# A change to a kernel

A Trainium2 kernel in Tile. Each change is traced through the code before it is run; then its result is given, and at the end why.

## The reference

~~~python
import math
import jax, jax.numpy as jnp
from jax import lax
import numpy as np
D_MODEL = 2048
BATCH = 1
SEQ = 512
DEPTH = 2
N_A_LAYERS = DEPTH // 2
N_B_LAYERS = DEPTH - N_A_LAYERS
S5_WIDTH = D_MODEL
S5_GROUP = 16
S5_GROUPS = S5_WIDTH // S5_GROUP
S5_STATE = 64
DT_MIN = 1e-3
DT_MAX = 1e-1
FOX_HEAD_DIM = 128
FOX_HEADS = D_MODEL // FOX_HEAD_DIM
FOX_WIDTH = FOX_HEADS * FOX_HEAD_DIM
Q_BLOCK = 128
RMS_EPS = 1e-6
NEG_INF = -1e30
kernel_name = "yoco_s5_fox_hybrid"
F32 = jnp.float32
def rmsnorm(x, g):
    xf = x.astype(F32)
    y = xf * lax.rsqrt(jnp.mean(xf * xf, axis=-1, keepdims=True) + RMS_EPS)
    return (y * g.astype(F32)).astype(x.dtype)
def s5_ssm(u, a_re, a_im, log_dt, b_re, b_im, c_re, c_im, d_skip):
    bsz, seq, _ = u.shape
    uf = u.astype(F32).reshape(bsz, seq, S5_GROUPS, S5_GROUP)
    dt = jnp.exp(log_dt.astype(F32))[:, None]
    ar = a_re.astype(F32)
    ai = a_im.astype(F32)
    mag = jnp.exp(ar * dt)
    abar_re = mag * jnp.cos(ai * dt)
    abar_im = mag * jnp.sin(ai * dt)
    den = ar * ar + ai * ai
    nr = abar_re - 1.0
    coef_re = (nr * ar + abar_im * ai) / den
    coef_im = (abar_im * ar - nr * ai) / den
    bu_re = jnp.einsum('bsgc,gpc->bsgp', uf, b_re.astype(F32))
    bu_im = jnp.einsum('bsgc,gpc->bsgp', uf, b_im.astype(F32))
    x_re = coef_re * bu_re - coef_im * bu_im
    x_im = coef_re * bu_im + coef_im * bu_re
    shape_a = (1, seq, S5_GROUPS, S5_STATE)
    a_seq_re = jnp.broadcast_to(abar_re, shape_a)
    a_seq_im = jnp.broadcast_to(abar_im, shape_a)
    def combine(left, right):
        a1r, a1i, b1r, b1i = left
        a2r, a2i, b2r, b2i = right
        return (a2r * a1r - a2i * a1i,
                a2r * a1i + a2i * a1r,
                a2r * b1r - a2i * b1i + b2r,
                a2r * b1i + a2i * b1r + b2i)
    _, _, h_re, h_im = lax.associative_scan(combine, (a_seq_re, a_seq_im, x_re, x_im), axis=1)
    y = (jnp.einsum('bsgp,gcp->bsgc', h_re, c_re.astype(F32))
         - jnp.einsum('bsgp,gcp->bsgc', h_im, c_im.astype(F32)))
    y = y + d_skip.astype(F32).reshape(S5_GROUPS, S5_GROUP) * uf
    return y.reshape(bsz, seq, S5_WIDTH)
def s5_layer(h, g_pre, g_post, w_in, a_re, a_im, log_dt, b_re, b_im, c_re, c_im, d_skip, w_glu, b_glu, w_out):
    xn = rmsnorm(h, g_pre)
    uz = xn @ w_in
    u, z = jnp.split(uz, 2, axis=-1)
    y = s5_ssm(u, a_re, a_im, log_dt, b_re, b_im, c_re, c_im, d_skip)
    y = jax.nn.gelu(y)
    y = y * jax.nn.sigmoid(y @ w_glu.astype(F32) + b_glu.astype(F32))
    y = y.astype(h.dtype) * jax.nn.silu(z)
    return h + rmsnorm(y @ w_out, g_post)
def shared_kv(h, g_kv, w_kv, b_f):
    bsz, seq, _ = h.shape
    kvf = rmsnorm(h, g_kv) @ w_kv
    k = kvf[..., :FOX_WIDTH]
    v = kvf[..., FOX_WIDTH:2 * FOX_WIDTH]
    f_logit = kvf[..., 2 * FOX_WIDTH:]
    k = k.reshape(bsz, seq, FOX_HEADS, FOX_HEAD_DIM).transpose(0, 2, 1, 3)
    v = v.reshape(bsz, seq, FOX_HEADS, FOX_HEAD_DIM).transpose(0, 2, 1, 3)
    log_f = jax.nn.log_sigmoid(f_logit.astype(F32) + b_f.astype(F32))
    cum = jnp.cumsum(log_f, axis=1).transpose(0, 2, 1)
    return k, v, cum
def fox_attention(q, k, v, cum):
    bsz, nh, seq, dh = q.shape
    nblk = seq // Q_BLOCK
    qb = q.reshape(bsz, nh, nblk, Q_BLOCK, dh).transpose(2, 0, 1, 3, 4)
    cb = cum.reshape(bsz, nh, nblk, Q_BLOCK).transpose(2, 0, 1, 3)
    kpos = jnp.arange(seq)
    scale = dh ** -0.5
    def block(args):
        q_i, c_i, i = args
        s = jnp.einsum('bhqd,bhkd->bhqk', q_i, k, preferred_element_type=F32) * scale
        s = s + c_i[..., :, None] - cum[:, :, None, :]
        qpos = i * Q_BLOCK + jnp.arange(Q_BLOCK)
        s = jnp.where(kpos[None, :] <= qpos[:, None], s, NEG_INF)
        p = jax.nn.softmax(s, axis=-1)
        return jnp.einsum('bhqk,bhkd->bhqd', p.astype(v.dtype), v)
    o = lax.map(block, (qb, cb, jnp.arange(nblk)))
    return o.transpose(1, 2, 0, 3, 4).reshape(bsz, nh, seq, dh)
def fox_layer(h, g_pre, g_post, w_in, w_out, k, v, cum):
    bsz, seq, _ = h.shape
    qz = rmsnorm(h, g_pre) @ w_in
    q, z = jnp.split(qz, 2, axis=-1)
    q = q.reshape(bsz, seq, FOX_HEADS, FOX_HEAD_DIM).transpose(0, 2, 1, 3)
    o = fox_attention(q, k, v, cum)
    o = o.transpose(0, 2, 1, 3).reshape(bsz, seq, FOX_WIDTH)
    o = o.astype(h.dtype) * jax.nn.silu(z)
    return h + rmsnorm(o @ w_out, g_post)
def setup_inputs(seed: int = 0) -> dict:
    key = jax.random.key(seed)
    ks = jax.random.split(key, 24)
    nrm = lambda k, shp, s: jax.random.normal(k, shp, F32) * s
    n = jnp.arange(S5_STATE, dtype=F32)
    a_re = -0.5 + nrm(ks[4], (N_A_LAYERS, S5_GROUPS, S5_STATE), 0.01)
    a_im = math.pi * n + nrm(ks[5], (N_A_LAYERS, S5_GROUPS, S5_STATE), 0.01)
    log_dt = jax.random.uniform(ks[6], (N_A_LAYERS, S5_GROUPS), F32, math.log(DT_MIN), math.log(DT_MAX))
    return {
        "x": nrm(ks[0], (BATCH, SEQ, D_MODEL), 1.0),
        "norm_pre": 1.0 + nrm(ks[1], (DEPTH, D_MODEL), 0.02),
        "norm_post": 1.0 + nrm(ks[2], (DEPTH, D_MODEL), 0.02),
        "s5_w_in": nrm(ks[3], (N_A_LAYERS, D_MODEL, 2 * S5_WIDTH), D_MODEL ** -0.5),
        "s5_a_re": a_re,
        "s5_a_im": a_im,
        "s5_log_dt": log_dt,
        "s5_b_re": nrm(ks[7], (N_A_LAYERS, S5_GROUPS, S5_STATE, S5_GROUP), (2 * S5_GROUP) ** -0.5),
        "s5_b_im": nrm(ks[8], (N_A_LAYERS, S5_GROUPS, S5_STATE, S5_GROUP), (2 * S5_GROUP) ** -0.5),
        "s5_c_re": nrm(ks[9], (N_A_LAYERS, S5_GROUPS, S5_GROUP, S5_STATE), S5_STATE ** -0.5),
        "s5_c_im": nrm(ks[10], (N_A_LAYERS, S5_GROUPS, S5_GROUP, S5_STATE), S5_STATE ** -0.5),
        "s5_d": nrm(ks[11], (N_A_LAYERS, S5_WIDTH), 1.0),
        "s5_w_glu": nrm(ks[12], (N_A_LAYERS, S5_WIDTH, S5_WIDTH), S5_WIDTH ** -0.5),
        "s5_b_glu": nrm(ks[13], (N_A_LAYERS, S5_WIDTH), 0.01),
        "s5_w_out": nrm(ks[14], (N_A_LAYERS, S5_WIDTH, D_MODEL), S5_WIDTH ** -0.5),
        "kv_norm": 1.0 + nrm(ks[15], (D_MODEL,), 0.02),
        "kv_w": nrm(ks[16], (D_MODEL, 2 * FOX_WIDTH + FOX_HEADS), D_MODEL ** -0.5),
        "kv_b_f": jax.random.uniform(ks[17], (FOX_HEADS,), F32, 2.0, 7.0),
        "fox_w_in": nrm(ks[18], (N_B_LAYERS, D_MODEL, 2 * FOX_WIDTH), D_MODEL ** -0.5),
        "fox_w_out": nrm(ks[19], (N_B_LAYERS, FOX_WIDTH, D_MODEL), FOX_WIDTH ** -0.5),
    }
def reference(x, norm_pre, norm_post, s5_w_in, s5_a_re, s5_a_im, s5_log_dt, s5_b_re, s5_b_im,
              s5_c_re, s5_c_im, s5_d, s5_w_glu, s5_b_glu, s5_w_out, kv_norm, kv_w, kv_b_f,
              fox_w_in, fox_w_out):
    h = x
    k = v = cum = None
    for layer in range(DEPTH):
        if layer < N_A_LAYERS:
            i = layer
            h = s5_layer(h, norm_pre[layer], norm_post[layer], s5_w_in[i], s5_a_re[i], s5_a_im[i],
                         s5_log_dt[i], s5_b_re[i], s5_b_im[i], s5_c_re[i], s5_c_im[i], s5_d[i],
                         s5_w_glu[i], s5_b_glu[i], s5_w_out[i])
        else:
            if layer == N_A_LAYERS:
                k, v, cum = shared_kv(h, kv_norm, kv_w, kv_b_f)
            j = layer - N_A_LAYERS
            h = fox_layer(h, norm_pre[layer], norm_post[layer], fox_w_in[j], fox_w_out[j], k, v, cum)
    return h
_drawn_inputs = setup_inputs
def setup_inputs(seed=0):
    import zlib
    import numpy as np
    out = dict(_drawn_inputs(seed))
    spreads = {}
    factors = {'s5_a_re': 8.0, 's5_b_glu': 8.0, 'kv_norm': 3.721}
    for name, (base, spread) in spreads.items():
        noise = np.random.default_rng([zlib.crc32(name.encode()), seed]).standard_normal(out[name].shape)
        drawn = base * np.exp(spread * noise) if base else spread * noise
        out[name] = __import__('jax').numpy.asarray(drawn.astype(out[name].dtype))
    for name, factor in factors.items():
        out[name] = (out[name] * factor).astype(out[name].dtype)
    return out
~~~

## The kernel

This version passes the check below. Parts that the changes do not touch are left out, as marked.

~~~python
import math
from contextlib import ExitStack
import numpy as np
import concourse.bass as bass
import concourse.bacc as bacc
import concourse.tile as tile
from concourse import mybir
from concourse.bass_utils import run_bass_kernel_spmd
F32 = mybir.dt.float32
F32R = mybir.dt.float32r
I32 = mybir.dt.int32
AF = mybir.ActivationFunctionType
ALU = mybir.AluOpType
AX = mybir.AxisListType
PSUM = bass.MemoryType.PSUM
DRAM = bass.MemoryType.DRAM
P = 128
S = 512
NQ = 4
CL = 8
NC = S // CL
EPS = 1e-6
MAGIC = 12582912.0
GELU_C = math.sqrt(2.0 / math.pi)
def _series(f, lo, hi, n):
    t = np.cos((2 * np.arange(400) + 1) * np.pi / 800)
    z = 0.5 * (hi - lo) * t + 0.5 * (hi + lo)
    a = np.stack([z ** (i + 1) for i in range(n)], 1)
    sc = np.abs(a).max(0)
    c = np.linalg.lstsq(a / sc, f(z) - 1.0, rcond=None)[0] / sc
    return [float(v) for v in c]
def _f_exp(z):
    return np.exp(z)
def _f_sin(z):
    r = np.sqrt(np.maximum(z, 1e-30))
    return np.sin(r) / r
def _f_cos(z):
    return np.cos(np.sqrt(np.maximum(z, 0)))
def _f_atanh(z):
    r = np.sqrt(np.maximum(z, 1e-30))
    return np.arctanh(r) / r
EXP_C = [1.0, 0.5, 1.0 / 6, 1.0 / 24, 1.0 / 120, 1.0 / 720, 1.0 / 5040]
SIN_C = _series(_f_sin, 0.0, (math.pi / 2) ** 2 * 1.01, 6)
COS_C = _series(_f_cos, 0.0, (math.pi / 2) ** 2 * 1.01, 6)
ATH_C = _series(_f_atanh, 0.0, 1.0 / 9, 7)
# ... lines 46 to 50 left out
class Kern:
    def __init__(self, tc, ctx, D):
        self.tc, self.ctx, self.nc = tc, ctx, tc.nc
        self.D, self.K, self.wb = D, D // P, 2
    def tt(self, out, a, b, op):
        self.nc.vector.tensor_tensor(out, a, b, op=op)
    def stt(self, out, a, s, b, op0, op1):
        self.nc.vector.scalar_tensor_tensor(out, a, s, b, op0=op0, op1=op1)
    def ts(self, out, a, s1, op0, s2=None, op1=None):
        if op1 is None:
            self.nc.vector.tensor_scalar(out, a, s1, None, op0=op0)
        else:
            self.nc.vector.tensor_scalar(out, a, s1, s2, op0=op0, op1=op1)
    def act(self, out, in_, f=AF.Copy, **kw):
        self.nc.scalar.activation(out, in_, f, **kw)
    def horner(self, q, z, cs):
        self.ts(q, z, cs[-1], ALU.mult)
        for c in reversed(cs[:-1]):
            self.stt(q, q, c, z, ALU.add, ALU.mult)
    def exp_acc(self, out, x, t, n, r, q):
        self.ts(x, x, -87.0, ALU.max, 88.0, ALU.min)
        self.ts(t, x, 1.0 / math.log(2.0), ALU.mult, MAGIC, ALU.add)
        self.ts(n, t, MAGIC, ALU.subtract)
        self.stt(r, n, -LN2_HI, x, ALU.mult, ALU.add)
        self.stt(r, n, -LN2_LO, r, ALU.mult, ALU.add)
        self.ts(t, t, 127.0, ALU.add)
        self.ts(n.bitcast(I32), t.bitcast(I32), 23, ALU.logical_shift_left)
        self.horner(q, r, EXP_C)
        self.stt(out, q, 1.0, n, ALU.add, ALU.mult)
# ... lines 80 to 93 left out
    def cmul(self, o_re, o_im, a_re, a_im, b_re, b_im, t1, t2, eng=None):
        e = eng or self.nc.vector
        e.tensor_tensor(t1, a_re, b_re, op=ALU.mult)
        e.tensor_tensor(t2, a_im, b_im, op=ALU.mult)
        e.tensor_tensor(o_re, t1, t2, op=ALU.subtract)
        e.tensor_tensor(t1, a_re, b_im, op=ALU.mult)
        e.tensor_tensor(t2, a_im, b_re, op=ALU.mult)
        e.tensor_tensor(o_im, t1, t2, op=ALU.add)
    def csq_unit(self, o_re, o_im, a_re, a_im, t):
        self.stt(o_im, a_re, 2.0, a_im, ALU.mult, ALU.mult)
        self.stt(t, a_im, -2.0, a_im, ALU.mult, ALU.mult)
        self.ts(o_re, t, 1.0, ALU.add)
    def bank(self, tag="b", name="bank"):
        return self.pp.tile([P, S], F32, tag=tag, name=name, bufs=(3 if tag == "proj" else 5))
    def piece(self, src, scale=None, pool=None, urgent=True, eng=None):
# ... lines 109 to 111 left out
        with self.tc.high_priority() if urgent else ExitStack():
            raw = self.wp.tile(shp, F32, tag="wraw", name="wraw", bufs=4)
# ... lines 114 to 116 left out
            hi = wp.tile(shp, F32R, tag=f"whi{n}", name="whi", bufs=2)
            lo = wp.tile(shp, F32R, tag=f"wlo{n}", name="wlo", bufs=2)
# ... lines 119 to 121 left out
    def stream(self, items, urgent=True):
        self.items, self.ready = list(items), []
        self.ahead(urgent)
    def ahead(self, urgent=True):
        if self.items and len(self.ready) < 1:
            key, w, scale, *eng = self.items.pop(0)
            hk = (8 * P + 64) // w.shape[-1]
            hk = max(n for n in range(1, min(hk, self.K) + 1) if self.K % n == 0)
            pcs = [self.piece(w[:, k:k + hk, :], None if scale is None else scale[:, k:k + hk], None, urgent, *eng)
                   for k in range(0, self.K, hk)]
            self.ready.append((key, pcs))
    def mm3(self, ps, hi, lo, xh, xl, k):
        mm = self.nc.tensor.matmul
        mm(ps, lhsT=hi, rhs=xh, start=(k == 0), stop=False)
        mm(ps, lhsT=lo, rhs=xh, start=False, stop=False)
        mm(ps, lhsT=hi, rhs=xl, start=False, stop=(k == self.K - 1))
    def proj(self, key, xh, xl, parts=None):
        nc, K = self.nc, self.K
# ... lines 140 to 143 left out
        for t0, t1, before in parts or [(0, S, None)]:
# ... lines 145 to 153 left out
        nc, K = self.nc, self.K
# ... lines 155 to 168 left out
    def tok_stage(self, w, g, xh, xl, slot, done, then=None):
        nc, K, D = self.nc, self.K, self.D
        nb = S // P
        gb = self.tp.tile([P, D], F32, tag="gb", name="gb")
        nc.sync.dma_start(gb, bass.AP(g.tensor, g.offset, [[0, P], [1, D]]))
        W = min(S, D)
        nch = D // W
        parts = [(c, 0, W) for c in range(nch - 1)] + [(nch - 1, 0, W // 2), (nch - 1, W // 2, W // 2)]
        ss = [self.cp.tile([P, 1, len(parts)], F32, tag=f"ss{b}", name="ss", bufs=2) for b in range(nb)]
# ... lines 178 to 181 left out
        def mm(ps, b, k, hi, lo):
            bs = slice(b * P, (b + 1) * P)
            nc.tensor.matmul(ps, lhsT=xh[k][:, bs], rhs=hi, start=(k == 0), stop=False)
            nc.tensor.matmul(ps, lhsT=xh[k][:, bs], rhs=lo, start=False, stop=False)
            nc.tensor.matmul(ps, lhsT=xl[k][:, bs], rhs=hi, start=False, stop=(k == K - 1))
        def evac(n, b, ps):
            c, f0, fw = parts[n]
            o = og[c, b][:, f0:f0 + fw]
            junk = self.tp.tile([P, fw], F32, tag="junk", name="junk", bufs=2)
            self.act(junk, ps, AF.Square, accum_out=ss[b][:, 0, n:n + 1])
            self.tt(o, ps, gb[:, c * W + f0:c * W + f0 + fw], ALU.mult)
# ... lines 193 to 218 left out
    def resid(self, b, c, out, o, r, x, last=(3,)):
        if c % 2 if b < S // P - 1 else c in last:
            self.act(o, o, AF.Copy, scale=r)
            self.nc.gpsimd.tensor_tensor(out, o, x, op=ALU.add)
        else:
            self.stt(out, o, r, x, ALU.mult, ALU.add)
    def split(self, src, hi, lo):
        self.act(hi, src)
        self.tt(lo, src, hi, ALU.subtract)
    def rsqrt(self, ss, scale, out_scale=1.0):
        nb = ss.shape[1]
        m = self.cp.tile([P, 4, nb], F32, tag=f"rs_m{nb}", name="rs_m", bufs=2)
# ... lines 231 to 248 left out
    def rows(self, r, out, pool, tag):
        nc = self.nc
        nb = S // P
        rb = pool.tile([P, nb, P], F32, tag=tag, name="rs_b", bufs=2 if tag == "ev" else 1)
        nc.vector.tensor_copy(rb, r.unsqueeze(2).to_broadcast([P, nb, P]))
        ps = self.bank(name="rows")
        for b in range(nb):
            nc.tensor.matmul(ps[:, b * P:(b + 1) * P], lhsT=rb[:, b, :], rhs=self.ident, start=True, stop=True)
        self.act(out, ps)
    def ssm_params(self, i):
        nc, NG = self.nc, self.NG
        sp = self.sp
        A, E, R, CO = self.AP, self.E, self.R, self.CO
        s1 = sp.tile([P, 16, NG], F32, tag="Bt", name="scr1")
        s2 = sp.tile([P, 17, NG], F32, tag="tmp", name="scr2")
        s3 = sp.tile([P, 15, NG], F32, tag="BT", name="scr3")
# ... lines 265 to 293 left out
        def pw(o, a, b, n_=1):
            bb = [A[:, c, :, b:b + 1] for c in (0, 1)]
            if n_ > 1:
                bb = [v.to_broadcast([P, NG, n_]) for v in bb]
            self.cmul(A[:, 0, :, o:o + n_], A[:, 1, :, o:o + n_], A[:, 0, :, a:a + n_], A[:, 1, :, a:a + n_],
                      bb[0], bb[1], w1[:, :, :n_], w2[:, :, :n_])
# ... lines 300 to 313 left out
                  for x in (2, 8))
        e = lambda b: (c[:, :, :, b], si[:, :, :, b])
        self.csq_unit(*e(2), *e(1), g)
        self.csq_unit(*e(4), *e(2), g)
        self.cmul(*e(3), *e(1), *e(2), w3[:, :, :, 0], w4[:, :, :, 0])
        b4 = [v.unsqueeze(3).to_broadcast([P, NG, 2, 3]) for v in e(4)]
        self.cmul(*e(slice(5, 8)), *e(slice(1, 4)), *b4, w3, w4)
        self.ts(E[:, :, 1, 0], E[:, :, 1, 2], -1.0, ALU.mult)
    def ssm_group(self, i, q0, nq):
        nc, sp = self.nc, self.sp
        bc = [P, nq, 32]
        B4 = self.B4 = sp.tile([P, nq, 3, 16], F32, tag="B4", name="B4")
        Ca = sp.tile([P, nq, 16, 2], F32, tag="Ca", name="Ca")
        Cb = sp.tile([P, nq, 16, 2], F32, tag="Cb", name="Cb")
        self.C4 = [v.rearrange("p q c s -> p q (c s)") for v in (Ca, Cb)]
        braw = sp.tile([P, nq, 3, 16], F32, tag="braw", name="braw")
        nc.sync.dma_start(braw[:, :, 1:3], i["ssm_b"][:, q0:q0 + nq])
        nc.sync.dma_start(Ca, i["ssm_c"][:, q0:q0 + nq])
        self.act(braw[:, :, 0], braw[:, :, 2], scale=-1.0)
        co = lambda c: self.CO[:, c, q0:q0 + nq].unsqueeze(2).to_broadcast(bc)
        two = lambda v, s: v[:, :, s:s + 2].rearrange("p q s c -> p q (s c)")
        t = sp.tile(bc, F32, tag="tmp", name="gt")
        self.tt(two(B4, 1), two(braw, 1), co(0), ALU.mult)
        self.tt(t, two(braw, 0), co(1), ALU.mult)
        self.tt(two(B4, 1), two(B4, 1), t, ALU.add)
        self.act(B4[:, :, 0], B4[:, :, 2], scale=-1.0)
        self.act(Cb, Ca[:, :, :, ::-1], scale=-1.0)
        self.act(Ca[:, :, :, 1], Ca[:, :, :, 1], scale=-1.0)
    def ssm_tables(self, i, j):
        nc, sp = self.nc, self.sp
        if j % 4 == 0:
            self.ssm_group(i, NQ * j, min(4 * NQ, self.NG - NQ * j))
        ql = NQ * (j % 4)
        qs = slice(NQ * j, NQ * j + NQ)
        T = {}
        rot = T["rot"] = sp.tile([P, NQ, 3, NC], F32, tag="rot", name="rot")
        rv = rot[:, :, 1:3].rearrange("p q s (a b) -> p q (s a) b", b=8)
        bc = [P, NQ, 16, 8]
        e8 = lambda s: self.E[:, qs, 1, s:s + 2].rearrange("p q s a -> p q (s a)").unsqueeze(3).to_broadcast(bc)
        e1 = lambda s: self.E[:, qs, 0, 1 + s].unsqueeze(2).to_broadcast(bc)
        t = sp.tile(bc, F32, tag="tmp", name="rt")
        self.tt(rv, e8(1), e1(0), ALU.mult)
        self.tt(t, e8(0), e1(1), ALU.mult)
        self.tt(rv, rv, t, ALU.add)
        self.act(rot[:, :, 0], rot[:, :, 2], scale=-1.0)
        dec = T["dec"] = self.dec[j % 2]
        self.act(dec[:, :, :, 1:], self.R[:, qs].unsqueeze(2).unsqueeze(3).to_broadcast([P, NQ, 2, NC - 1]))
        Bt = sp.tile([P, NQ, 2, 16, CL], F32, tag="Bt", name="Bt")
        bv = Bt.rearrange("p q s c t -> p q (s c) t")
        bc = [P, NQ, 32, CL]
        pw = lambda c: self.AP[:, c, qs, 0:CL].unsqueeze(2).to_broadcast(bc)
        vv = lambda s: self.B4[:, ql:ql + NQ, s:s + 2].rearrange("p q s c -> p q (s c)").unsqueeze(3).to_broadcast(bc)
        t = sp.tile(bc, F32, tag="tmp", name="btt")
        self.tt(bv, pw(0), vv(1), ALU.mult)
        self.tt(t, pw(1), vv(0), ALU.mult)
        self.tt(bv, bv, t, ALU.add)
        BT = T["BT"] = sp.tile([P, NQ, 2, P], F32, tag="BT", name="BT")
        for q0 in range(0, NQ, 2):
            bps = self.bank(name="btps").rearrange("p (q c g) -> p q c g", q=2, c=2)
            for q in range(2):
                for c in range(2):
                    nc.tensor.transpose(bps[:, q, c, :], Bt[:, q0 + q, c].rearrange("p c t -> p (c t)"), self.ident)
            self.act(BT[:, q0:q0 + 2], bps)
        return T
    def ssm_kernel(self, j, T):
        nc, sp = self.nc, self.sp
        ql = NQ * (j % 4)
        qs = slice(NQ * j, NQ * j + NQ)
        Et = T["E"] = sp.tile([P, NQ, CL + 1, 16, 2], F32, tag="Et", name="Et", bufs=2)
        ev = Et.rearrange("p q t c s -> p q t (c s)")
        bc = [P, NQ, CL + 1, 32]
        pe = lambda c: self.AP[:, c, qs, :].unsqueeze(3).to_broadcast(bc)
        ve = lambda s: self.C4[s][:, ql:ql + NQ].unsqueeze(2).to_broadcast(bc)
        t = sp.tile(bc, F32, tag="tmp", name="ett")
        self.tt(ev, pe(0), ve(0), ALU.mult)
        self.tt(t, pe(1), ve(1), ALU.mult)
        self.tt(ev, ev, t, ALU.add)
        bb = self.bb[j % 2]
        for h in range(2):
            ph = slice(64 * h, 64 * h + 64)
            self.act(bb[ph, :, :, h, :], self.B4[ph, ql:ql + NQ, 1:3])
        kps = self.bank(name="kps")[:, :P]
        for q in range(NQ):
            for c in range(2):
                nc.tensor.matmul(kps[32 * q:32 * q + 32, :], lhsT=bb[:, q, c].rearrange("p g c -> p (g c)"),
                                 rhs=Et[:, q, 0:CL, :, c].rearrange("p t c -> p (t c)"),
                                 start=(c == 0), stop=(c == 1))
        kt = self.ktp[j % 2]
        self.stt(kt[:, 112:P], self.eye16, self.vec["d"][:, j:j + 1], kps[:, :16], ALU.mult, ALU.add)
        self.act(kt[:, P:240], kps[:, 16:])
        kd = self.dp.tile([8, 16, 240], F32, tag="kd", name="kd", bufs=2)
        nc.sync.dma_start(kd.rearrange("g c n -> (g c) n"), kt)
        M = T["M"] = sp.tile([P, 8, P], F32, tag="M", name="M", bufs=2)
        for g in range(8):
            s = kd[g]
            nc.sync.dma_start(M[:, g, :], bass.AP(s.tensor, s.offset, [[240, 16], [16, 8], [1, P]]))
    def ssm_u(self, j, ps):
        nc, sp = self.nc, self.sp
        u = sp.tile([P, CL, NC], F32, tag="u", name="u", bufs=2)
        self.tt(u.rearrange("p t k -> p k t"), ps.rearrange("p (k t) -> p k t", t=CL),
                self.rstd.rearrange("p (k t) -> p k t", t=CL), ALU.mult)
        ub = self.dp.tile([16, CL, 8, NC], F32, tag="ub", name="ub", bufs=2)
        for t in range(CL):
            nc.sync.dma_start(ub[:, CL - 1 - t].rearrange("c g k -> g c k"), u[:, t, :])
        U = sp.tile([P, 8, NC], F32, tag="U", name="U", bufs=3)
        nc.sync.dma_start(U, ub.rearrange("c t g k -> (c t) g k"))
        return U
    def ssm_scan(self, j, U, T):
        nc, sp = self.nc, self.sp
        xps = [self.bank(name="xps").rearrange("p (q g k) -> p q g k", q=NQ, g=2) for _ in range(2)]
        for c in range(2):
            for q in range(NQ):
                nc.tensor.matmul(xps[c][:, q].rearrange("p g k -> p (g k)"), lhsT=T["BT"][:, q, c, :],
                                 rhs=U[:, 2 * q:2 * q + 2, :].rearrange("p g k -> p (g k)"), start=True, stop=True)
        X = sp.tile([P, NQ, 2, NC], F32, tag="X", name="X")
        for h in range(2):
            ph = slice(64 * h, 64 * h + 64)
            for c in range(2):
                self.act(X[ph, :, c], xps[c][ph, :, h, :])
        rot = T["rot"]
        bc = [P, NQ, 2, NC]
        c_ = rot[:, :, 1:2].to_broadcast(bc)
        t = sp.tile(bc, F32, tag="rt2", name="zt")
        Z = sp.tile(bc, F32, tag="Z", name="Z")
        self.tt(t, rot[:, :, ::-2], X[:, :, ::-1], ALU.mult)
        self.tt(Z, X, c_, ALU.mult)
        self.tt(Z, Z, t, ALU.add)
        G = sp.tile(bc, F32, tag="X", name="G")
        fl = lambda v: v.rearrange("p q c k -> p (q c k)")
        nc.vector.tensor_tensor_scan(fl(G), fl(T["dec"]), fl(Z), 0.0, op0=ALU.mult, op1=ALU.add)
        t = sp.tile(bc, F32, tag="rt2", name="ht")
        W = sp.tile(bc, F32, tag="Z", name="hw")
        self.tt(t, rot[:, :, ::2], G[:, :, ::-1], ALU.mult)
        self.tt(W, G, c_, ALU.mult)
        self.tt(W, W, t, ALU.add)
        H = self.Hbd
        for h in range(2):
            ph = slice(64 * h, 64 * h + 64)
            self.act(H[ph, :, :, h, 1:], W[ph, :, :, :NC - 1])
    def ssm_y(self, j, U, T):
        nc, sp = self.nc, self.sp
        yps = self.bank(name="yps").rearrange("p (g k) -> p g k", k=NC)
        H, Et, M = self.Hbd, T["E"], T["M"]
        for q in range(NQ):
            o = yps[:, 2 * q:2 * q + 2, :].rearrange("p g k -> p (g k)")
            for c in range(2):
                nc.tensor.matmul(o, lhsT=Et[:, q, 1:CL + 1, :, c].rearrange("p t c -> p (t c)"),
                                 rhs=H[:, q, c].rearrange("p g k -> p (g k)"), start=(c == 0), stop=False)
            for g in range(2):
                nc.tensor.matmul(yps[:, 2 * q + g, :], lhsT=M[:, 2 * q + g, :], rhs=U[:, 2 * q + g, :],
                                 start=False, stop=(g == 1))
        a = sp.tile([P, 8, NC], F32, tag="ga", name="ga")
        th = sp.tile([P, 8, NC], F32, tag="gt", name="gt")
        g_ = sp.tile([P, 8, NC], F32, tag="gy", name="gy", bufs=2)
        self.act(a, yps, AF.Square)
        self.act(a, a, AF.Copy, scale=0.044715, bias=1.0)
        self.tt(a, yps, a, ALU.mult)
        self.act(th, a, AF.Tanh, scale=GELU_C)
        self.stt(g_, th, 1.0, yps, ALU.add, ALU.mult)
        for g in range(8):
            nc.sync.dma_start(self.y_d[j][g].rearrange("c t k -> t c k"), g_[:, g, :])
    def silu2(self, out, z):
        self.act(out, z, AF.Tanh, scale=0.5)
        self.stt(out, out, 1.0, z, ALU.add, ALU.mult)
    def setup(self, i):
        nc, K, tc = self.nc, self.K, self.tc
        op = lambda name, **kw: self.ctx.enter_context(tc.tile_pool(name=name, bufs=1, **kw))
        cp = self.cp = op("const")
        self.wp = op("w")
        self.ap_ = op("acts")
        self.dp = op("dram", space=DRAM)
        self.pp = op("psum", space=PSUM)
        names = ["pre0", "pre1", "kv", "d", "b"]
        vecs = cp.tile([P, len(names), K], F32, name="vecs")
        nc.gpsimd.dma_start(vecs, i["vecs"])
        self.ident = cp.tile([P, P], F32, name="ident")
        nc.gpsimd.dma_start(self.ident, i["c_ident"])
        self.eye16 = cp.tile([P, 16], F32, name="eye16")
        nc.gpsimd.dma_start(self.eye16, i["c_eye16"])
        self.vec = {n: vecs[:, x, :] for x, n in enumerate(names)}
        self.rstd = cp.tile([P, S], F32, name="rstd")
        self.y_d = [self.dp.tile([8, 16, CL, NC], F32, name=f"y_d{k}") for k in range(K)]
        self.z_d = [self.dp.tile([P, S], F32, name=f"z_d{k}") for k in range(K)]
        self.h_d = [self.dp.tile([P, K * P], F32, name=f"h_d{b}") for b in range(S // P)]
    def act_tile(self, which, k, dt=F32R):
        return self.ap_.tile([P, S], dt, tag=f"{which}{k}", name=f"{which}{k}")
    def load(self, src, name):
        t = self.tp.tile([P, S], F32, tag="ld", name=name, bufs=3)
        self.nc.sync.dma_start(t, src)
        return t
    def order_a(self):
        K = self.K
        n0 = max(1, K // 4)
        n1 = max(1, K // 5)
        seq = [("z", j) for j in range(max(1, n0 - 1))]
        seq += [("u", j) for j in range(min(2, K))]
        z = n0
        seq += [("z", j) for j in range(max(1, n0 - 1), n0)]
        seq += [("tab", 0), ("ker", 0)]
        for s in range(K):
            seq.append(("scan", s))
            if s + 2 < K:
                seq.append(("u", s + 2))
            elif z < K:
                seq.append(("z", z))
                z += 1
            seq.append(("y", s))
            if s + 1 < K:
                seq.append(("tab", s + 1))
            while z < K - n1 and (z - n0) < (K - n0 - n1) * (s + 1) / K:
                seq.append(("z", z))
                z += 1
            if s + 1 < K:
                seq.append(("ker", s + 1))
        return seq + [("z", j) for j in range(z, K)]
    def phase_a(self, i):
        nc, K, tc = self.nc, self.K, self.tc
        self.NG = NQ * K
        with ExitStack() as ctx:
            sp = self.sp = ctx.enter_context(tc.tile_pool(name="ssm", bufs=1))
            self.AP = sp.tile([P, 2, self.NG, CL + 1], F32, name="apow")
            self.E = sp.tile([P, self.NG, 2, 3, 8], F32, name="phasors")
            self.R = sp.tile([P, self.NG], F32, name="rdec")
            self.CO = sp.tile([P, 3, self.NG], F32, name="coef")
            seq = self.order_a()
            ws = [((c, j), i["w_in"][j + (K if c == "z" else 0)], None) for c, j in seq if c in "uz"]
            xin = [("ga", 1), ("gt", 1), ("X", 1), ("Z", 1), ("rt2", 1), ("gy", 2), ("gy", 2),
                   ("u", 2), ("u", 2), ("U", 3), ("U", 3), ("U", 3), ("zt", 2), ("zt", 2)]
            zero = sp.tile([P, S], F32, tag="BT", name="zero")
            nc.vector.memset(zero, 0.0)
            warm = self.bank(name="warm")
            for _ in range(3):
                nc.tensor.matmul(warm, lhsT=zero[:, :P], rhs=zero, start=True, stop=True)
            hk = min(8, K)
            q4 = min(4, K)
            two, xh, xl = [[], []], [], []
            hl = {}
            def w_part(n, k0):
                if k0 % hk == 0:
                    shp = [P, hk, P]
                    raw = self.wp.tile(shp, F32, tag="wraw", name="wraw", bufs=4)
                    p2, th, tl, b = (self.wp, "whi", "wlo", 2) if k0 == 0 else (sp, "M", "Et", 2)
                    hl[n] = (raw, p2.tile(shp, F32R, tag=th, name="whi", bufs=b),
                             p2.tile(shp, F32R, tag=tl, name="wlo", bufs=b))
                    two[n].append(hl[n][1:])
                r, h, l = (v[:, k0 % hk:k0 % hk + q4] for v in hl[n])
                nc.sync.dma_start(r, ws[n][1][:, k0:k0 + q4, :])
                self.act(h, r)
                self.tt(l, r, h, ALU.subtract)
            def x_part(k):
                tg, nb_ = xin[k % len(xin)]
                x = sp.tile([P, S], F32, tag=tg, name="xin", bufs=nb_)
                nc.sync.dma_start(x, i["xT"][k])
                h, l = self.act_tile("ah", k), self.act_tile("al", k)
                g = self.vec["pre0"][:, k:k + 1]
                self.act(h, x, AF.Copy, scale=g)
                self.stt(l, x, g, h, ALU.mult, ALU.subtract)
                xh.append(h)
                xl.append(l)
            for k in range(0, K, q4):
                w_part(0, k)
                x_part(k)
                x_part(k + 1)
                w_part(1, k)
                for k_ in range(k + 2, k + q4):
                    x_part(k_)
            self.weng = nc.sync
            self.stream(ws[2:], urgent=False)
            self.weng = nc.gpsimd
            first = [self.bank("proj", "proj") for _ in range(2)]
            for k in range(K):
                for ps, pcs in zip(first, two):
                    hi, lo = pcs[k // hk]
                    self.mm3(ps, hi[:, k % hk, :], lo[:, k % hk, :], xh[k], xl[k], k)
            self.dec = [sp.tile([P, NQ, 2, NC], F32, name=f"dec{b}") for b in range(2)]
            self.bb = [sp.tile([P, NQ, 2, 2, 16], F32, name=f"bb{b}") for b in range(2)]
            self.ktp = [sp.tile([P, 240], F32, name=f"ktp{b}") for b in range(2)]
            self.Hbd = sp.tile([P, NQ, 2, 2, NC], F32, name="hbd")
            for t in self.dec + self.bb + self.ktp + [self.Hbd]:
                nc.gpsimd.memset(t, 0.0)
            T, U = {}, {}
            for n, (c, j) in enumerate(seq):
                if n < 2:
                    ps = first[n]
                elif c in "zu":
                    ps = self.proj((c, j), xh, xl)
                if n == 0:
                    nch = self.D // S if self.D > S else 1
                    wd = self.D // nch
                    ss = self.cp.tile([P, S // P, nch], F32, tag="ss", name="ss0", bufs=2)
                    for b in range(S // P):
                        for q in range(nch):
                            tg, nb_ = (("gy", 2), ("u", 2), ("U", 3))[(b * nch + q) % 3]
                            x = sp.tile([P, wd], F32, tag=tg, name="xs", bufs=nb_)
                            nc.sync.dma_start(x, i["x"][b * P:(b + 1) * P, q * wd:(q + 1) * wd])
                            self.act(x, x, AF.Square, accum_out=ss[:, b, q:q + 1])
                    with tc.high_priority():
                        rstd = self.rsqrt(ss, 1.0 / self.D)
                if (c, j) == ("z", K - 1):
                    self.z_last = ps
                elif c == "z":
                    z = sp.tile([P, S], F32, tag="zt", name="zt", bufs=2)
                    self.act(z, ps)
                    (nc.sync if n < 2 else nc.scalar).dma_start(self.z_d[j], z)
                elif c == "u":
                    if j == 0:
                        self.rows(rstd, self.rstd, sp, "ga")
                    U[j] = self.ssm_u(j, ps)
                elif c == "tab":
                    T[j] = self.ssm_tables(i, j)
                elif c == "ker":
                    self.ssm_kernel(j, T[j])
                elif c == "scan":
                    self.ssm_scan(j, U[j], T[j])
                elif c == "y":
                    self.ssm_y(j, U[j], T[j])
                if n == 0:
                    self.ssm_params(i)
    def load_y(self, i, pool):
        nc, K = self.nc, self.K
        yh, yl, pcs = [], [], []
        nat = lambda v: v.rearrange("p (k t) -> p t k", t=CL)
        tk = lambda v: v.rearrange("p (t k) -> p t k", t=CL)
        ys = [pool.tile([P, S], F32, name=f"yld{k}") for k in range(K)]
        for k, y in enumerate(ys):
            nc.sync.dma_start(y, self.y_flat(k))
        hk = min(8, K)
        for k, y in enumerate(ys):
            if k % hk == 0:
                pcs.append(self.piece(i["w_glu"][0][:, k:k + hk, :], urgent=False))
            h, l = self.act_tile("ah", k), self.act_tile("al", k)
            self.act(nat(h), tk(y))
            self.tt(nat(l), tk(y), nat(h), ALU.subtract)
            yh.append(h)
            yl.append(l)
            if k == hk - 1:
                z = pool.tile([P, S], F32, name="z_last")
                self.act(z, self.z_last)
                nc.scalar.dma_start(self.z_d[K - 1], z)
        self.stream([(("g", f), i["w_glu"][f], None) for f in range(1, K)])
        self.ready.insert(0, (("g", 0), pcs))
        return yh, yl
    def y_flat(self, k):
        return self.y_d[k].rearrange("g c t k -> (g c) (t k)")
    def phase_b(self, i, yh, yl):
        nc, K, tp = self.nc, self.K, self.tp
        nat = lambda v: v.rearrange("p (k t) -> p t k", t=CL)
        tk = lambda v: v.rearrange("p (t k) -> p t k", t=CL)
        hb = self.cp.tile([P, K], F32, name="hb")
        self.ts(hb, self.vec["b"], 0.5, ALU.mult)
        for f in range(K):
            z = self.load(self.z_d[f], "zld")
            y = self.load(self.y_flat(f), "yld2")
            t1 = tp.tile([P, S], F32, tag="t1", name="gth", bufs=2)
            self.tt(z, z, self.rstd, ALU.mult)
            self.act(t1, z, AF.Tanh, scale=0.5)
            self.stt(z, t1, 1.0, z, ALU.add, ALU.mult)
            self.tt(nat(z), nat(z), tk(y), ALU.mult)
            ps = self.proj(("g", f), yh, yl)
            th = tp.tile([P, S], F32, tag="t1", name="gth", bufs=2)
            self.act(th, ps, AF.Tanh, scale=0.25, bias=hb[:, f:f + 1])
            self.stt(th, th, 1.0, z, ALU.add, ALU.mult)
            self.split(th, self.BH[:, f], self.BL[:, f])
    def phase_c(self, i):
        nc, K, D, tp = self.nc, self.K, self.D, self.tp
        BH, BL = self.BH, self.BL
        nb = S // P
        W = min(S, D)
        nch, nf = D // W, W // P
        xs = {}
        for b in range(nb):
            for c in range(nch):
                x = xs[c, b] = self.act_tile("ah", nb * c + b, F32)[:, :W]
                nc.sync.dma_start(x, i["x"][b * P:(b + 1) * P, c * W:(c + 1) * W])
        ss2 = self.cp.tile([P, nb, nch], F32, tag="ss", name="ss2", bufs=2)
        hs = {}
        def done(b, og, ss):
            with self.tc.high_priority():
                r = self.rsqrt(ss, 1.0 / (64.0 * D), 0.125)
                for c in range(nch):
                    self.resid(b, c, og[c], og[c], r, xs[c, b], ())
                    hs[c, b] = og[c]
            for c in range(nch):
                nc.gpsimd.dma_start(self.h_d[b][:, c * W:(c + 1) * W], og[c])
        def then(b):
            for c in range(nch):
                ps = self.bank("b" if c % 2 else "proj", "hT")[:, :W].rearrange("p (f t) -> p f t", t=P)
                for f in range(nf):
                    nc.tensor.transpose(ps[:, f], hs[c, b][:, f * P:(f + 1) * P], self.ident)
                o = (slice(None), slice(c * nf, (c + 1) * nf), slice(b * P, (b + 1) * P))
                self.split(ps, BH[o], BL[o])
            for c in range(nch):
                junk = tp.tile([P, W], F32, tag="junk", name="junk", bufs=2)
                self.act(junk, hs[c, b], AF.Square, accum_out=ss2[:, b, c:c + 1])
        slot = lambda n: self.act_tile("al", n, F32)[:, :W]
        self.tok_stage(i["w_out"], i["g_post0"], self.bh, self.bl, slot, done, then)
        items = self.items_d(i)
        self.stream([w + (nc.gpsimd,) for w in items])
        t2 = (nb - 2) * P
        self.ps0 = self.proj(("k", 0), self.bh, self.bl,
                             [(0, t2, None), (t2, S, lambda: (then(nb - 2), then(nb - 1)))])
        self.rcol = self.rsqrt(ss2, 1.0 / D)
    def order_d(self):
        K = self.K
        out = []
        for h in range(K):
            if h % 2 == 0:
                steps = "ktqovszt" if h else "kvqzs"
            elif h == K - 1:
                steps = "qkoszo" if h > 1 else "qtkoszo"
            else:
                steps = "koqzs" if h > 1 else "ktqozs"
            out += [(c, h) for c in steps]
        return out
    def items_d(self, i):
        K = self.K
        kv, g1 = self.vec["kv"], self.vec["pre1"]
        src = {"k": lambda h: (i["kv_k"][h], kv), "q": lambda h: (i["w_fox"][h], g1),
               "v": lambda h: (i["kv_v"][h // 2 - 1] if h else i["kv_vf"], kv), "z": lambda h: (i["w_fox"][K + h], g1)}
        return [((c, h),) + src[c](h) for c, h in self.order_d() if c in src]
    def forget(self, i, ps):
        nc, cp, K = self.nc, self.cp, self.K
# ... lines 736 to 740 left out
        self.mask = cp.tile([P, P], F32, name="mask")
# ... lines 742 to 759 left out
    def cumulate(self, tri, ones, lf, row):
        nc, cp, K = self.nc, self.cp, self.K
# ... lines 762 to 768 left out
        self.cq = cp.tile(shp, F32, name="cq")
# ... lines 770 to 774 left out
        self.c_d = self.dp.tile([16, S], F32, name="c_d")
        nc.sync.dma_start(self.c_d, row)
    def gates(self, h):
        nc, ap = self.nc, self.atp
        nb = S // P
        src = self.c_d[h]
        B = ap.tile([P, nb, P], F32, tag="ck", name="ck")
        nc.sync.dma_start(B.rearrange("p b k -> p (b k)"), bass.AP(src.tensor, src.offset, [[0, P], [1, S]]))
        Bm = ap.tile([P, nb, P], F32, tag="ckm", name="ckm")
        nc.gpsimd.tensor_tensor(Bm, B, self.mask.unsqueeze(1).to_broadcast([P, nb, P]), op=ALU.add)
        return B.rearrange("p b k -> p (b k)"), Bm
    def scores(self, h, kh, kl, qh, ql):
# ... lines 787 to 790 left out
        st = ap.tile([P, 3, nb], F32, tag="sst", name="sst", bufs=2)
        for b in range(nb):
# ... lines 793 to 798 left out
            with self.tc.high_priority():
# ... lines 800 to 803 left out
                p = ap.tile([P, w], F32, tag=f"P{b}", name=f"P{b}")
# ... lines 805 to 808 left out
                self.ts(p, p, rs, ALU.mult)
            Ps.append(p)
        return Ps
    def transp(self, Ps):
# ... lines 813 to 815 left out
        for k in range(nb):
# ... lines 817 to 820 left out
            h = ap.tile([P, n], F32R, tag=f"PTh{k}", name=f"PTh{k}")
            l = ap.tile([P, n], F32R, tag=f"PTl{k}", name=f"PTl{k}")
            self.split(tp[:, :n], h, l)
            out.append((h, l))
        return out
    def pv(self, h, PT, vh, vl, silz):
# ... lines 827 to 836 left out
        t = self.atp.tile([P, S], F32, tag="ev", name="oz", bufs=2)
# ... lines 838 to 841 left out
    def phase_d(self, i):
        nc, K, tc = self.nc, self.K, self.tc
        hh, hl, cp = self.bh, self.bl, self.cp
        oh, ol = [], []
        with ExitStack() as ctx:
            ap = self.atp = ctx.enter_context(tc.tile_pool(name="att", bufs=1, reuse_waits="tile"))
            def pair(ps, tag, s):
                e = ap.tile([P, S], F32, tag="ev", name=f"{tag}e", bufs=2)
                self.stt(e, ps, s, self.rstd, ALU.mult, ALU.mult)
                a = ap.tile([P, S], F32R, tag=f"{tag}h", name=f"{tag}h")
                b = ap.tile([P, S], F32R, tag=f"{tag}l", name=f"{tag}l")
                self.split(e, a, b)
                return a, b
            nb = S // P
            st = {}
            def step_t():
                st["PT"] = self.transp(st["Ps"])
            def halves(between):
                return [(0, S // 2, None), (S // 2, S, between)]
            for c, h in self.order_d():
# ... lines 862 to 866 left out
                elif c == "v":
                    vh = ap.tile([P, nb, 2 * P], F32R, tag="vh", name="vh")
                    vl = ap.tile([P, nb, 2 * P], F32R, tag="vl", name="vl")
# ... lines 870 to 879 left out
                elif c == "z":
                    ps = self.proj((c, h), hh, hl, halves(step_t) if h == K - 1 else
                                   halves(lambda: self.cumulate(*gates)) if h == 0 else None)
                    z = ap.tile([P, S], F32, tag="ev", name="ze", bufs=2)
                    sz = ap.tile([P, S], F32, tag="sz", name="sz")
# ... lines 885 to 890 left out
                else:
                    a, b = self.pv(len(oh), st["PT"], vh, vl, sz)
                    oh.append(a)
                    ol.append(b)
        return oh, ol
    def phase_e(self, i, out, oh, ol):
        nc, D = self.nc, self.D
        nb = S // P
        W = min(S, D)
        nch = D // W
        hs = {}
        hb, ob = (self.bp.tile([P, D // P * S], F32, tag=t, name=t + "e") for t in ("BH", "BL"))
# ... lines 903 to 907 left out
        def done(b, og, ss):
            r = self.rsqrt(ss, 1.0 / (4.0 * D), 0.5)
            for c in range(nch):
                h = hs[c, b]
                self.resid(b, c, h, og[c], r, h)
                nc.sync.dma_start(out[b * P:(b + 1) * P, c * W:(c + 1) * W], h)
        self.tok_stage(i["w_fo"], i["g_post1"], oh, ol, lambda n: flat(ob, n), done)
    def run(self, i, out):
# ... lines 916 to 919 left out
        pool = lambda c, n: c.enter_context(tc.tile_pool(name=n, bufs=1, reuse_waits="tile"))
# ... lines 921 to 923 left out
        self.BH, self.BL = (self.bp.tile([P, self.K, S], F32R, tag=n, name=n) for n in ("BH", "BL"))
# ... lines 925 to 936 left out
def layouts(inp):
    g = {k: np.ascontiguousarray(np.asarray(v)) for k, v in inp.items()}
    D = g["x"].shape[-1]
    K = D // P
    c = np.ascontiguousarray
    def wt(w, n=P):
        return c(w.reshape(K, P, -1, n).transpose(2, 1, 0, 3))
    def wc(w):
        return c(w.reshape(K, P, -1, min(S, D)).transpose(2, 1, 0, 3))
    def vec(v):
        return v.reshape(K, P).T
# ... lines 948 to 955 left out
    H = K
# ... lines 957 to 965 left out
    NG = D // 32
    def st(v):
        return v.reshape(NG, P).T
# ... lines 969 to 978 left out
def build(nc, arrays, D):
    K = D // P
    ins = {k: nc.dram_tensor(k, v.shape, mybir.dt.from_np(v.dtype), kind="ExternalInput").ap()
           for k, v in arrays.items()}
    out = nc.dram_tensor("out", (S, D), F32, kind="ExternalOutput").ap()
    with tile.TileContext(nc) as tc, ExitStack() as ctx:
        Kern(tc, ctx, D).run(ins, out)
def kernel(**inputs):
    arrays, D = layouts(inputs)
    nc = bacc.Bacc("TRN2", target_bir_lowering=False, num_devices=1)
    build(nc, arrays, D)
    r = run_bass_kernel_spmd(nc, [arrays], core_ids=[0])
    return np.asarray(r.results[0]["out"]).reshape(1, S, D)
~~~

## The check

Each version is built for the chip and then run in the instruction-level simulator with its race detector on. The run must end, and the outputs must be finite and agree with the reference within bounds. A version can fail by a data race, a semaphore race, a deadlock, NaN or inf, wrong values, a read of memory that it has not written, or a refusal by the build. The simulator fills memory that was never written with NaN and refuses most reads of bytes that still belong to an earlier tile. Tile gives a tile its slot at its first write; tiles of one tag take their slots in the order in which the code first writes them, while other ready work may be reordered; a deadlock over slots is found when the kernel is built.

## Change 1, to the kernel above

~~~diff
--- before.py
+++ after.py
@@ -511,13 +511,14 @@
         seq += [("z", j) for j in range(max(1, n0 - 1), n0)]
         seq += [("tab", 0), ("ker", 0)]
         for s in range(K):
+            if s:
+                seq.append(("y", s - 1))
             seq.append(("scan", s))
             if s + 2 < K:
                 seq.append(("u", s + 2))
             elif z < K:
                 seq.append(("z", z))
                 z += 1
-            seq.append(("y", s))
             if s + 1 < K:
                 seq.append(("tab", s + 1))
             while z < K - n1 and (z - n0) < (K - n0 - n1) * (s + 1) / K:
@@ -525,7 +526,8 @@
                 z += 1
             if s + 1 < K:
                 seq.append(("ker", s + 1))
-        return seq + [("z", j) for j in range(z, K)]
+        rest = [("z", j) for j in range(z, K)]
+        return seq + rest[:1] + [("y", K - 1)] + rest[1:]
     def phase_a(self, i):
         nc, K, tc = self.nc, self.K, self.tc
         self.NG = NQ * K
~~~

### Trace

1. Hunks in order.
 - Hunk 1 adds `if s: seq.append(("y", s - 1))` at the head of each trip and removes `seq.append(("y", s))` after the `u`/`z` choice. It shifts `ssm_y`, which touches `yps` (PSUM tag "b"), `ga`, `gt`, `gy`, `Hbd`, `Et`, `M`, `U[j]` and `y_d[j]`.
 - Hunk 2 places `("y", K - 1)` after the first leftover `z`. It touches the same names, next to the `proj` banks.

2. The sequence for D = 2048: K = 16, n0 = 4, n1 = 3. The prefix is z0 z1 z2 u0 u1 z3 tab0 ker0.
 - Trip 0: scan0 u2 tab1 z4 ker1.
 - Trip 1: y0 scan1 u3 tab2 z5 ker2.
 - Trip 7: y6 scan7 u9 tab8 z8 ker8.
 - Trip 14: y13 scan14 z12 tab15 ker15.
 - Trip 15: y14 scan15 z13.
 - Here z = 14. So `rest` is z14, z15 and the tail is z14 y15 z15. Each y from 0 to 15 appears once, after its own scan and ker.

3. Does the weight stream still match? `ws` keeps only `c in "uz"`, and the relative order of u and z entries is the same as before. The first two entries remain z0 and z1, which `first[n]` serves. The inside of `proj` is left out, but its keys arrive in the order of `ws`.

4. `Hbd` is one buffer. `ssm_scan` writes `H[ph, :, :, h, 1:]`, and `ssm_y` reads `H[:, q, c]`. Could scan s overwrite state that y s-1 still needs? The code now runs y6, then scan7, so the order is scan6, y6, scan7, and Tile tracks the write after read. Had the y been placed after the scan, H would hold the wrong block; `seq.append(("y", s - 1))` stands before `seq.append(("scan", s))`.

5. `Et` and `M` have `bufs=2`. ker1 now precedes y0, so are two live and no third wanted? At ker8, Et7 and M7 are pending for y7, while Et8 takes the slot of Et6, whose last reader y6 came in trip 7 before scan7. For the first trips, the startup weight halves for k0 = 8 use two slots of `M` and two of `Et`. Their readers are the `mm3` calls before the loop, so ker0 and ker1 can take them. Two slots suffice, with no slack.

6. `U` has `bufs=3`. At u9 in trip 7, U7 and U8 are live and U9 needs the slot of U6. The last reader is y6, which precedes scan7 and u9. First trip: u2 comes with U0 and U1 live, and the third slot comes from `xin`/`xs` tiles whose accesses are earlier. Last: u15 in trip 13 needs U12, read by y12 at that trip's head. No cycle arises.

7. Tables that y no longer separates: `rot` and `BT` have one slot. tab8 rewrites them after scan7 has read them, and y reads neither. `dec[j % 2]` for tab8 was last read by scan6. B4 and C4 serve tab and ker only: tab8 starts a new group after ker7. `bb` and `ktp` are used inside ker. T[j] is a new dictionary each time, so T[7]["E"] and T[7]["M"] keep their names until y7.

8. PSUM: tag "b" has 5 banks, "proj" 3. `xps`, `btps`, `kps` and `yps` are each written and evacuated inside one step, so none is held across the moved boundary. The accumulation in `yps` keeps its order: for each q, `start=(c == 0)`, then the `M` products with `start=False`. The Trainium skill says that a later start clears bits over the bank and not data; the earlier q regions are finished by then, and nothing new shares that bank.

9. The tail: `self.z_last = ps` holds a proj bank after z15. y15 now comes between z14 and z15 but takes a "b" bank, so z15 does not wait on it through slots. Is y15 inside the `ssm` pool? It is in `seq`, which the loop finishes before the ExitStack closes. `load_y` then reads `y_d[15]`, whose writing DMAs were traced first, so the DRAM dependency orders them.

10. Operands, shapes and arithmetic are those of the former `ssm_y`; no allocation grows and no engine receives a new instruction kind. The left-out parts (`proj`, `piece`, `ssm_params`) do not read y state in any printed line.

11. Weighing: no fault was found. The riskiest new overlap is Et/M of s+1 written while y s is pending, closed by `bufs=2` and by y s-1 running at the trip's head; next is `Hbd`, closed by y s-1 preceding scan s. The forecast is a pass with unchanged values.

Verdict before the run: it passes the check (chance of passing: 93 in 100).

### Result

The version passed the check.

## Why change 1 passed

A near version gave wrong values:

~~~text
output 0 (1, 512, 2048): relative error 4.271e-02 (under 2e-2 is asked for); farthest at (0, 344, 804): -1.4642205238342285 for -2.0700340270996094
~~~

From that version to this one:

~~~diff
--- before.py
+++ after.py
@@ -512,7 +512,7 @@
         seq += [("tab", 0), ("ker", 0)]
         for s in range(K):
-            seq.append(("scan", s))
             if s:
                 seq.append(("y", s - 1))
+            seq.append(("scan", s))
             if s + 2 < K:
                 seq.append(("u", s + 2))
~~~

`self.Hbd` is one tile with no second slot. `ssm_scan` fills it through `self.act(H[ph, :, :, h, 1:], W[ph, :, :, :NC - 1])`, and `ssm_y` reads it as `H[:, q, c]`. Nothing labels its contents by block, whereas `U[j]` and `T[j]` are picked by j. Block s - 1 must therefore be consumed before scan s is traced. The rule comes from the code: Tile keeps the traced order of accesses to the tile and cannot know which block was meant.

The passing order appends `("y", s - 1)` before `("scan", s)`, so the trace runs scan 6, y 6, scan 7, and `("y", K - 1)` follows the loop with no later scan.

The near version differs only in that order. Its `("y", s - 1)` met the state of block s and combined it with `Et`, `M` and `U` of block s - 1. That holds for y 0 to y 14; only y 15 saw its own state. All accesses stay ordered, so the result is finite and wrong, matching "relative error 4.271e-02". The message names no tile, but the moved line is the only difference.

The other lifetimes also hold: `Et` and `M` have two slots for blocks s - 1 and s, and U9 reuses the slot of U6 after y 6.

The trace in hindsight. The forecast was right. Step 4 decided it: "the order is scan6, y6, scan7", and it foresaw the near version's fault in "H would hold the wrong block". The recount of step 2 agrees: z8 falls in trip 7, z12 in trip 14, z13 in trip 15, and z14 and z15 remain. Step 11 put `Et`/`M` ahead of `Hbd`; the near version's run shows that `Hbd` was the place that breaks. Steps 3 and 10 lean on the left-out insides of `proj`, `piece` and `ssm_params`, as they say. The pass settles the slot doubts of steps 5 and 6 for the build and the simulator; a chip run is not run.

To carry over. When a consumer step is delayed past other steps in a software pipeline, list every buffer it reads that is not indexed by block, and check that the delayed read still precedes the next producer's write in traced order. Tile orders the accesses as traced and cannot tell that the block is the wrong one.
